# A change to a kernel

A Trainium2 kernel in Tile. Each change is traced through the code before it is run; then its result is given, and at the end why.

## The inputs

From the reference program:

~~~python
D_MODEL = 1024
BATCH = 1
SEQ = 512
DEPTH = 1
MLA_HEADS = 8
MLA_Q_RANK = 256
MLA_KV_RANK = 128
MLA_NOPE = 64
MLA_ROPE = 32
MLA_V = 64
ROPE_THETA = 10000.0
DSA_HEADS = 8
DSA_KV_HEADS = 2
DSA_HEAD_DIM = 64
IDX_HEADS = 8
IDX_DIM = 32
IDX_TOPK_MAX = 256
N_EXPERTS = 32
TOP_K = 4
D_EXPERT = D_MODEL
SWIGLU_ALPHA = 1.702
SWIGLU_LIMIT = 7.0
NORM_EPS = 1e-6
NEG_INF = -1e30
Q_BLOCK = 128
MOE_BLOCK = 128
MIX_WIDTH = MLA_HEADS * MLA_V + DSA_HEADS * DSA_HEAD_DIM
IN_SPLITS = (MLA_Q_RANK, MLA_KV_RANK, MLA_ROPE,
             DSA_HEADS * DSA_HEAD_DIM, DSA_KV_HEADS * DSA_HEAD_DIM, DSA_KV_HEADS * DSA_HEAD_DIM,
             IDX_HEADS * IDX_DIM, IDX_DIM, IDX_HEADS)
IN_WIDTH = sum(IN_SPLITS)
DEPTH_2 = 2
HEAD_DIM = 64
HGRN_WIDTH = D_MODEL // 4
HGRN_HEADS = HGRN_WIDTH // HEAD_DIM
HGRN_CHUNK = 64
FOURIER_WIDTH = D_MODEL // 4
FOURIER_GROUPS = FOURIER_WIDTH // HEAD_DIM
ATTN_WIDTH = D_MODEL // 2
ATTN_HEADS = ATTN_WIDTH // HEAD_DIM
D_FF = 4 * D_MODEL
def setup_inputs(seed=0):
    out = dict(first_inputs(seed))
    for name, value in second_inputs(seed + 1).items():
        if name != "x":
            out[name + "_2"] = value
    return out
def setup_inputs(seed=0):
    import zlib
    import numpy as np
    out = dict(_drawn_inputs(seed))
    spreads = {}
    factors = {'g_post_mix': 8.0,
     'g_pre_ffn': 3.311,
     'g_post_ffn': 8.0,
     'g_q_a': 8.0,
     'g_kv_a': 8.0,
     'b_router': 5.115,
     'b_mlp1': 8.0,
     'b_mlp2': 8.0,
     'attn_norm_w_2': 3.951,
     'hgrn_lower_bounds_2': 4.31,
     'final_norm_w_2': 2.705}
    for name, (base, spread) in spreads.items():
        noise = np.random.default_rng([zlib.crc32(name.encode()), seed]).standard_normal(out[name].shape)
        drawn = base * np.exp(spread * noise) if base else spread * noise
        out[name] = jnp.asarray(drawn.astype(out[name].dtype))
    for name, factor in factors.items():
        out[name] = (out[name] * factor).astype(out[name].dtype)
    return out
~~~

## The kernel

This version passes the check below. Parts that the changes do not touch are left out, as marked.

~~~python
import math
from contextlib import ExitStack
import numpy as np
import concourse.bass as bass
import concourse.tile as tile
from concourse import mybir
from concourse.bass import ds
F32 = mybir.dt.float32
F32R = mybir.dt.float32r
BF = mybir.dt.bfloat16
I32 = mybir.dt.int32
U8 = mybir.dt.uint8
AF = mybir.ActivationFunctionType
OP = mybir.AluOpType
AX = mybir.AxisListType
PSUM = bass.MemoryType.PSUM
DRAM = bass.MemoryType.DRAM
P = 128
S = 512
D = 1024
NT = S // P
KD = D // P
NE = 32
NB = 96
# ... lines 25 to 40 left out
    mult = np.zeros(d.shape)
# ... lines 42 to 63 left out
class K:
    def __init__(self, tc, A, out, dbg=None, upto=99):
        self.tc, self.nc, self.A, self.out, self.dbg, self.upto = tc, tc.nc, A, out, dbg or {}, upto
# ... lines 67 to 79 left out
        DVE = self.nc.vector
# ... lines 81 to 89 left out
        for _ in range(3):
# ... lines 91 to 100 left out
        return pool.tile([P, 4, 512], F32, name="raw")
# ... lines 102 to 110 left out
    def wsplit(self, hp, lp, raw, kt=4, engine=None):
        nk, n = raw.shape[1], raw.shape[2]
        h = hp.tile([P, kt, 512], F32R, name="whi")[:, :nk, :n]
        l = lp.tile([P, kt, 512], F32R, name="wlo")[:, :nk, :n]
        self.split(h, l, raw, engine)
        return h, l
    def build(self):
        tc = self.tc
        with ExitStack() as ctx:
            E = ctx.enter_context
            self.cp = E(tc.tile_pool(name="consts", bufs=1))
            self.dr = E(tc.tile_pool(name="dr", bufs=1, space=DRAM))
            self.sm = E(tc.tile_pool(name="small", bufs=2, reuse_waits="tile"))
            self.xs = self.cp.tile([P, NT, D], F32, name="xs")
            self.raw = E(tc.tile_pool(name="rawp", bufs=3, reuse_waits="tile"))
            self.rawx, self.nraw = None, 0
            with tc.tile_pool(name="cq", bufs=1, side="right", reuse_waits="tile") as self.cq:
                with tc.tile_pool(name="ps", bufs=1, space=PSUM) as self.ps:
                    self.first_block()
                self.hip = E(tc.tile_pool(name="hip", bufs=2, reuse_waits="tile"))
                self.lop = E(tc.tile_pool(name="lop", bufs=2, reuse_waits="tile"))
                if self.upto >= 2:
                    with tc.tile_pool(name="psm", bufs=1, space=PSUM) as self.ps:
                        self.moe()
                self.ps = E(tc.tile_pool(name="ps2", bufs=1, space=PSUM))
# ... lines 136 to 138 left out
    def pa(self, name="pa"):
        return self.ps.tile([P, 512], F32, name=name, tag="a", bufs=4)
    def pb(self, name="pb"):
        return self.ps.tile([P, 512], F32, name=name, tag="b", bufs=2)
    def py(self, name="py"):
        return self.ps.tile([P, 512], F32, name=name, tag="y", bufs=2)
    def first_block(self):
        nc, tc, A, cp, cq = self.nc, self.tc, self.A, self.cp, self.cq
        DVE, ACT, PE, POOL = nc.vector, nc.scalar, nc.tensor, nc.gpsimd
# ... lines 148 to 154 left out
        self.bhd = self.dr.tile([64, 2 * D], F32, name="bhd")
        self.gall = cq.tile([P, P], F32, name="gall")
        with tc.tile_pool(name="pjd", bufs=1, reuse_waits="tile") as pjd:
# ... lines 158 to 163 left out
            self.hip = c2.enter_context(tc.tile_pool(name="hi1", bufs=2, reuse_waits="tile"))
            self.lop = c2.enter_context(tc.tile_pool(name="lo1", bufs=2, reuse_waits="tile"))
# ... lines 166 to 170 left out
            self.ident = ident = cp.tile([P, P], F32, name="ident")
# ... lines 172 to 243 left out
            def chunk(cols):
                sp = [self.wsplit(self.hip, self.lop, self.wload(win, 4 * h, 4, cols)) for h in range(2)]
                return [(sp[k // 4][0][:, k % 4, :], sp[k // 4][1][:, k % 4, :]) for k in range(KD)]
            def mtile(ch, c0, n=P):
                pt = self.pa()
                for k in range(KD):
                    wh, wl = ch[k]
# ... lines 251 to 256 left out
            for t in range(NT):
                pt = self.pa()
                for k in range(KD):
                    wh, wl = ch[k]
# ... lines 261 to 265 left out
            with tc.tile_pool(name="pr", bufs=1, side="right", reuse_waits="tile") as pr:
# ... lines 267 to 271 left out
                pq = c4.enter_context(tc.tile_pool(name="pq", bufs=1, side="right", reuse_waits="tile"))
# ... lines 273 to 305 left out
                sel = self.index_scores(pq, qiT, kiT, cl, posk, dist, rest())
# ... lines 307 to 314 left out
    def modrow(self, w, nk=4):
        PE, ACT = self.nc.tensor, self.nc.scalar
        pm = self.pa()
        for g in range(0, KD, nk):
            o = g % 4
            wh, wl = self.wsplit(self.hip, self.lop, w[g // 4][:, o:o + nk, :], nk)
# ... lines 321 to 326 left out
    def constants_on_chip(self, tmp):
        nc, A, cp, cq = self.nc, self.A, self.cp, self.cq
        DVE, POOL = nc.vector, nc.gpsimd
# ... lines 330 to 349 left out
        self.trb = cq.tile([P, 2, P], BF, name="trb")
# ... lines 351 to 354 left out
        self.dmp = cq.tile([P, 2], F32, name="dmp")
        DVE.tensor_scalar(self.dmp[:, 0:1], self.ipf, float(S), None, OP.add)
        DVE.tensor_scalar(self.dmp[:, 1:2], self.dmp[:, 0:1], -1.0, None, OP.mult)
        self.eye2 = cq.tile([P, NE], F32, name="eye2")
        DVE.tensor_tensor(self.eye2, self.ident[:, 0:32], self.ident[:, 32:64], OP.add)
        self.mk = cq.tile([P, NT, NE], BF, name="mk")
        self.rk = cq.tile([P, NT, NE], F32, name="rk")
        self.vals = cq.tile([P, NT, NE, 6], BF, name="vals")
# ... lines 363 to 366 left out
    def rope_tables(self, tmp, posi, frq):
        nc, cp = self.nc, self.cp
        DVE, ACT, PE = nc.vector, nc.scalar, nc.tensor
        sm = self.sm
        pf = sm.tile([8, P], F32, name="pf", bufs=1)
        DVE.tensor_copy(pf, posi)
        pt = self.pb()
# ... lines 374 to 401 left out
    def attend(self, pool, units, scale, pump=None, lag=1):
        nc = self.nc
        DVE, ACT, PE = nc.vector, nc.scalar, nc.tensor
# ... lines 405 to 429 left out
        def stage_c(s):
# ... lines 431 to 435 left out
            nb = us[0]["n"] // P
# ... lines 437 to 454 left out
    def latent_inputs(self, pq, cl):
        nc, A, sm = self.nc, self.A, self.sm
        DVE, ACT, PE = nc.vector, nc.scalar, nc.tensor
# ... lines 458 to 475 left out
    def index_scores(self, pq, qiT, kiT, cl, posk, dist, beside):
        nc, sm, caus = self.nc, self.sm, self.caus
        DVE, ACT, PE = nc.vector, nc.scalar, nc.tensor
# ... lines 479 to 481 left out
        def topk():
            for i in range(NT - 1, 0, -1):
                n = (i + 1) * P
                w = work[:, woff[i]:woff[i] + n]
                for _ in range(16):
                    m8 = sm.tile([P, 8], F32, name="m8", bufs=2)
# ... lines 488 to 496 left out
        sel = topk()
# ... lines 498 to 517 left out
        for _ in beside:
            pass
        return sel
    def attention_m(self, k1, cl, ym, sel):
        nc, tc, A, cp = self.nc, self.tc, self.A, self.cp
        DVE, ACT, PE = nc.vector, nc.scalar, nc.tensor
        ident, caus, sm, clT, wkv = self.ident, self.caus, self.sm, self.clT, self.wkv
# ... lines 525 to 527 left out
        with ExitStack() as c:
# ... lines 529 to 531 left out
            self.hip = c.enter_context(tc.tile_pool(name="hi2", bufs=2, reuse_waits="tile"))
            self.lop = c.enter_context(tc.tile_pool(name="lo2", bufs=2, reuse_waits="tile"))
# ... lines 534 to 593 left out
            def prep(h):
                def f():
# ... lines 596 to 601 left out
                    pq = self.pa()
# ... lines 603 to 629 left out
    def attention_d(self, qd, kd, vd, ym, dist, modf):
        nc, tc, A, cp, cq, sm, xs = self.nc, self.tc, self.A, self.cp, self.cq, self.sm, self.xs
        DVE, ACT, PE = nc.vector, nc.scalar, nc.tensor
        ident = self.ident
        doff = [0, 128, 384, 768]
        order = list(range(NT - 1, -1, -1))
        trb, mk, rk, vals = self.trb, self.mk, self.rk, self.vals
        with ExitStack() as c:
            pa3, pw3, p3 = [c.enter_context(tc.tile_pool(name=n, bufs=1, reuse_waits="tile")) for n in ("pa3", "pw3", "p3")]
# ... lines 639 to 653 left out
            def weights(h, j):
                wh = pw3.tile([P, 4, 512], F32R, name=f"woh{j}")
                wl = pw3.tile([P, 4, 512], F32R, name=f"wol{j}")
# ... lines 657 to 662 left out
            def columns(src):
                yh = p3.tile([P, 4, P], F32R, name="yh", bufs=4)
                yl = p3.tile([P, 4, P], F32R, name="yl", bufs=4)
                self.split(yh, yl, src)
                return yh, yl
            def product(t, h, j, y):
                pt = self.pa()
                js = slice(512 * j, 512 * j + 512)
                wh, wl = ws[h, j]
                for k in range(4):
                    self.mm3(pt, y[0][:, k, :], y[1][:, k, :], wh[:, k, :], wl[:, k, :], k == 0, k == 3)
                if h:
                    DVE.tensor_tensor(mix[:, t, js], mix[:, t, js], pt, OP.add)
                    ss = sm.tile([P, 2], F32, name="ssm") if j == 0 else sums[t]
                    jk = p3.tile([P, 512], BF, name="jk")
                    ACT.activation(jk, mix[:, t, js], AF.Square, accum_out=ss[:, j:j + 1])
                    sums[t] = ss
                else:
                    ACT.copy(mix[:, t, js], pt)
            def total(ss):
                s1 = sm.tile([P, 1], F32, name="s1")
                DVE.tensor_tensor(s1, ss[:, 0:1], ss[:, 1:2], OP.add)
                return self.rsqrt_mean(sm, s1, D, 1)
            def finish(t):
                tm, x1 = mix[:, t, :], xs[:, t, :]
                rs = total(sums.pop(t))
                ss = sm.tile([P, 2], F32, name="ssm")
                for j in range(2):
# ... lines 691 to 693 left out
                    jk = p3.tile([P, 512], BF, name="jk")
                    ACT.activation(jk, x1[:, js], AF.Square, accum_out=ss[:, j:j + 1])
                later.append((steps[0] + 5, lambda: router(t, ss)))
            def biases():
                rows = [x.rearrange("e (q n) -> (e q) n", n=512) for x in (A["b_mlp1"][0], self.bhd[0:32, :], self.bhd[32:64, :])]
                for c0 in (0, 256):
                    cs = slice(c0, c0 + 256)
                    b = p3.tile([P, 256], F32, name="bl")
                    bt = p3.tile([P, 256], F32R, name="bt")
                    nc.sync.dma_start(b, rows[0][:, cs])
                    ACT.activation(bt, b, AF.Copy)
                    DVE.tensor_tensor(b, b, bt.bitcast(F32), OP.subtract)
                    nc.sync.dma_start(rows[1][:, cs], bt.bitcast(F32))
                    nc.sync.dma_start(rows[2][:, cs], b)
                    yield
            def beside():
                yield from weights(0, 0)
                ym_ = {}
                for t in order:
# ... lines 713 to 716 left out
                    if t == order[1]:
                        yield from weights(0, 1)
                yield from biases()
                one = p3.tile([1, P], F32, name="one")
                DVE.memset(one, 1.0)
                pt = self.pb()
                for k in range(KD):
                    PE.matmul(pt[0:1, :NE], self.mcol[:, k:k + 1], wr[:, k, :], start=k == 0, stop=k == KD - 1)
                shr = p3.tile([1, NE], F32, name="shr")
                DVE.tensor_copy(shr, pt[0:1, :NE])
                pt = self.pb()
                PE.matmul(pt[:, :NE], one, shr, start=True, stop=True)
                DVE.tensor_tensor(br, br, pt[:, :NE], OP.add)
                DVE.tensor_tensor(wr, wr, self.mcol[:, 8:16].unsqueeze(2).to_broadcast([P, KD, NE]), OP.mult)
                yield
                for nt, t in enumerate(order):
                    product(t, 0, 1, ym_.pop(t))
# ... lines 734 to 736 left out
                for nt, t in enumerate(order):
                    while done[0] < 8 * (nt + 1):
                        yield
                    y = columns(yd.pop(t).rearrange("p (k n) -> p k n", k=4))
# ... lines 741 to 749 left out
            def router(t, ss):
                hT = p3.tile([P, KD, P], F32, name="hT")
                pl = self.py()
                for g in range(2):
                    pt = self.pb()
                    for k in range(4):
                        kk = 4 * g + k
                        PE.transpose(pt[:, k * P:(k + 1) * P], xs[:, t, kk * P:(kk + 1) * P], ident)
                    ACT.copy(hT[:, 4 * g:4 * g + 4, :], pt.rearrange("p (k n) -> p k n", k=4))
                for k in range(KD):
                    PE.matmul(pl[:, :NE], hT[:, k, :], wr[:, k, :], start=k == 0, stop=k == KD - 1)
                rs = total(ss)
                lg = p3.tile([P, NE], F32, name="lg", bufs=2)
                DVE.scalar_tensor_tensor(lg, pl[:, :NE], rs, br, OP.mult, OP.add)
                m8 = p3.tile([P, 8], F32, name="rm8", bufs=2)
                DVE.max(out=m8, in_=lg)
                DVE.tensor_copy(m4[:, 0:TOPK], m8[:, 0:TOPK])
                mr = p3.tile([P, NE], F32, name="mr", bufs=2)
                DVE.match_replace(out=mr, in_to_replace=m4, in_values=lg, imm_value=REPL)
                DVE.tensor_tensor(mk[:, t, :], lg, mr, OP.is_gt)
                before = order[:order.index(t)]
                pr = self.py()
                for q, u in enumerate(before):
                    PE.matmul(pr[:, :NE], trb[:, 1, :], mk[:, u, :], start=q == 0, stop=False)
                PE.matmul(pr[:, :NE], trb[:, 0, :], mk[:, t, :], start=not before, stop=True)
                DVE.scalar_tensor_tensor(rk[:, t, :], pr[:, :NE], 1.0, mk[:, t, :], OP.add, OP.mult)
                tm = mix[:, t, :]
                DVE.scalar_tensor_tensor(tm, xs[:, t, :], rs, sc2, OP.mult, OP.mult)
                DVE.tensor_tensor(tm, tm, sh2, OP.add)
                nc.sync.dma_start(self.h2d[t * P:(t + 1) * P, :], tm)
                g = p3.tile([P, NE], F32, name="gm", bufs=2)
                n0 = sm.tile([P, 2], F32, name="n0")
                DVE.tensor_scalar(n0[:, 0:1], m8[:, 0:1], -1.0, None, OP.mult)
                ACT.activation(g, lg, AF.Exp, bias=n0[:, 0:1])
                DVE.tensor_tensor(g, g, mk[:, t, :], OP.mult)
                DVE.tensor_reduce(out=n0[:, 1:2], in_=g, axis=AX.X, op=OP.add)
                DVE.reciprocal(n0[:, 1:2], n0[:, 1:2])
                DVE.tensor_scalar(g, g, n0[:, 1:2], None, OP.mult)
                pt = self.pb()
                PE.transpose(pt[:NE, :P], g, ident)
                ACT.copy(self.gall[NE * t:NE * t + NE, :], pt[:NE, :P])
                for q in range(3):
                    v = vals[:, t, :, 3 + q:4 + q].rearrange("p e o -> p (e o)")
                    DVE.tensor_copy(v, g)
                    if q < 2:
                        DVE.tensor_tensor(g, g, v, OP.subtract)
            later, steps = [], [0]
            bg = beside()
            units = []
            for i in order:
                n = (i + 1) * P
                for h in range(8):
                    bt = {}
                    def prep(i=i, h=h, n=n, bt=bt):
                        if h == 0:
                            yd[i] = pa3.tile([P, S], F32, name="yd", bufs=2)
                        b = pa3.tile([P, S], F32, name="bias", bufs=3)
# ... lines 807 to 811 left out
                    units.append(dict(
                        n=n, score=score, mask=lambda n=n, bt=bt: bt["t"][:, :n], prep=prep,
                        value=lambda b, h=h: vd[:, b, (h // 4) * 64:(h // 4) * 64 + 64], ev=ACT.copy if i < 2 else DVE.tensor_copy,
                        out=lambda yp, i=i: ACT.copy(yd[i], yp)))
            def pump(n):
                done[0] = n
                steps[0] += 1
                next(bg, None)
                while later and later[0][0] <= steps[0]:
                    later.pop(0)[1]()
            self.attend(pa3, units, 0.125, pump, lag=2)
            for _ in bg:
                pump(32)
            for _, f in later:
                f()
        self.dump("x1a", xs.rearrange("p a b -> p (a b)"))
    def moe(self):
        nc, tc, A, cp, sm = self.nc, self.tc, self.A, self.cp, self.sm
        DVE, ACT, PE, POOL = nc.vector, nc.scalar, nc.tensor, nc.gpsimd
        ident, iof, ipf, trb, dmp, eye2 = self.ident, self.iof, self.ipf, self.trb, self.dmp, self.eye2
        mk, rk, vals = self.mk, self.rk, self.vals
        w1 = A["w_mlp1"][0]
        w2 = A["w_mlp2"][0]
        with ExitStack() as c:
            E = c.enter_context
            self.rawx = E(tc.tile_pool(name="rawy", bufs=2, reuse_waits="tile"))
            hips = [self.hip, self.hip, E(tc.tile_pool(name="hix", bufs=1, reuse_waits="tile"))]
            lops = [self.lop, self.lop, E(tc.tile_pool(name="lox", bufs=1, reuse_waits="tile"))]
            pm = E(tc.tile_pool(name="pm", bufs=1, reuse_waits="tile"))
            def wide_bank(name, banks):
                return self.ps.tile([P, 512 * banks], F32, name=name, tag=name)
# ... lines 843 to 848 left out
            raws, sp = {}, {}
            nxt = [0, 0]
            def load_to(i):
                while nxt[0] <= min(i, len(seq) - 1):
                    w, e, k = seq[nxt[0]]
                    v = self.rawtile().rearrange("p a b -> p (a b)")
                    if w == 1:
                        nc.sync.dma_start(v, w1[e][k * P:(k + 1) * P, :])
                    else:
                        nc.sync.dma_start(v.rearrange("p (k n) -> p k n", k=2),
                                          w2[e][k * P:(k + 2) * P, :].rearrange("(k p) n -> p k n", p=P))
                    raws[nxt[0]] = v.rearrange("p (a b) -> p a b", a=4)
                    nxt[0] += 1
            def split_to(i):
                while nxt[1] <= min(i, len(seq) - 1):
                    load_to(nxt[1])
                    sp[nxt[1]] = self.wsplit(hips[nxt[1] % 3], lops[nxt[1] % 3], raws.pop(nxt[1]))
                    nxt[1] += 1
            self.nraw = -1
            load_to(2)
# ... lines 869 to 895 stand in the diff
                pt = columns(src)
                for g in range(2):
                    gs = slice(4 * g, 4 * g + 4)
                    self.split(h[:, gs, :], l[:, gs, :], pt[:, g, :4 * NB].rearrange("p (k n) -> p k n", k=4))
                return h, l
            def columns(src):
                pt = wide_bank("b", 2).rearrange("p (g n) -> p g n", g=2)
                for k in range(KD):
                    PE.transpose(pt[:, k // 4, k % 4 * NB:(k % 4 + 1) * NB], src[:, k * P:(k + 1) * P], ident[:NB, :NB])
                return pt
            def swiglu(ph, act):
                v = ph.rearrange("p (f two) -> p f two", two=2)
                gl = pm.tile([P, D], F32, name="gl")[:NB, :]
                ln = pm.tile([P, D], F32, name="ln")[:NB, :]
                sg = pm.tile([P, D], F32, name="sg")[:NB, :]
                DVE.tensor_scalar(gl, v[:, :, 0], 7.0, None, OP.min)
                ACT.activation(sg, gl, AF.Sigmoid, scale=1.702)
                DVE.tensor_scalar(ln, v[:, :, 1], 7.0, -7.0, OP.min, OP.max)
                yield
                DVE.scalar_tensor_tensor(ln, ln, 1.0, gl, OP.add, OP.mult)
                yield
                DVE.tensor_tensor(act, ln, sg, OP.mult)
# ... lines 918 to 940 stand in the diff
                nn = 4 // kt
                for n in range(nn if sel is not None else 0):
                    PE.matmul(out[:, 512 * n:512 * n + 512], sel, bh[:, 512 * n:512 * n + 512], start=True, stop=False)
                for i in range(KD // kt):
                    split_to(pos + LA)
                    load_to(pos + 5)
                    between(i)
                    wh, wl = sp.pop(pos)
                    for k in range(kt):
                        kk = kt * i + k
                        for q, (x, w) in enumerate(((lh, wh), (lh, wl), (ll, wh))):
                            for n in range(nn):
                                PE.matmul(out[:, 512 * n:512 * n + 512], x[:, kk, :], w[:, nn * k + n, :],
                                          start=sel is None and kk + q == 0, stop=kk == KD - 1 and q == 2)
                    pos += 1
            def further_blocks():
                with tc.For_i(0, self.n_extra, 1) as it:
# ... lines 958 to 963 stand in the diff
                    DVE.tensor_tensor(eq, rk, eob, OP.mult)
                    rme = pm.tile([P, NT], F32, name="rme")
                    DVE.tensor_reduce(out=rme, in_=eq, axis=AX.X, op=OP.add)
                    DVE.tensor_scalar(rme, rme, ex[:, 1:2], 1.0, OP.subtract, OP.subtract)
                    vx = pm.tile([P, NT, 6], BF, name="vx")
                    DVE.tensor_copy(vx, vals[:, :, 0, :])
                    ve = pm.tile([P, NT, NE], F32, name="ve")
                    vr = pm.tile([P, NT, 1], F32, name="vr")
                    for q in range(3):
                        DVE.tensor_tensor(ve, vals[:, :, :, 3 + q:4 + q].rearrange("p t e o -> p t (e o)"), eob, OP.mult)
                        DVE.tensor_reduce(out=vr.rearrange("p t o -> p (t o)"), in_=ve, axis=AX.X, op=OP.add)
                        DVE.tensor_copy(vx[:, :, 3 + q:4 + q], vr)
# ... lines 976 to 982 stand in the diff
                    DVE.tensor_reduce(out=sc1, in_=eoh, axis=AX.X, op=OP.add)
                    DVE.tensor_copy(sel, sc1.to_broadcast([P, NB]))
                    wi = pm.tile([P, KD], F32, name="wi")
                    wii = pm.tile([P, 3, KD], I32, name="wii")
                    for k in range(KD):
                        DVE.tensor_scalar(wi[:, k:k + 1], ipf, float(k * P), None, OP.add)
                    DVE.tensor_scalar(ex[:, 0:1], ex[:, 0:1], float(D), None, OP.mult)
                    DVE.tensor_scalar(wi, wi, ex[:, 0:1], None, OP.add)
                    DVE.tensor_copy(wii[:, 2, :], wi)
# ... lines 992 to 1008 stand in the diff
                                    PE.matmul(outs[2 * c + n], xT[:, k, :], w[:, 512 * n:512 * n + 512], start=not bias and k == 0, stop=k == KD - 1)
                    def banks(t, n):
                        return [t[:, 512 * j:512 * j + 512] for j in range(n)]
                    tr(xg)
                    ph = wide_bank("ph", 4)[:NB, :]
                    dense(banks(ph, 4), w1.rearrange("e k (h n) -> (e k h) n", h=2), (0, 1), True)
                    for _ in swiglu(ph, act):
                        pass
# ... lines 1017 to 1027 stand in the diff
                if e < NE:
                    s = st[e]
                    s["act"] = pm.tile([P, D], F32, name="act", bufs=2)[:NB, :]
                    ph = wide_bank("ph", 4)[:NB, :]
                    def between(i):
# ... lines 1033 to 1041 stand in the diff
                    glu = swiglu(ph, s["act"])
                    next(glu)
                if e > 0:
# ... lines 1045 to 1053 stand in the diff
                        row = pm.tile([NB, 1], F32, name="row")
                        DVE.tensor_copy(row, s["isc"])
                        back = pm.tile([NB, NT, P], F32R, name="back")
                        for t in range(NT):
                            DVE.tensor_scalar(back[:, t, :], iof[:NB, :], float(t * P), row, OP.add, OP.is_equal)
                    gemm(py, s["aT"][0], s["aT"][1], None, 2, lambda i: next(glu, None))
                    if e == NE:
                        yh = pm.tile([NB, D], F32R, name="yh")
                        yl = pm.tile([NB, D], F32R, name="yl")
                        ACT.activation(yh, py, AF.Copy, scale=s["gate"])
                        DVE.scalar_tensor_tensor(yl, py, s["gate"], yh.bitcast(F32), OP.mult, OP.subtract)
                    else:
                        ACT.activation(yo, py, AF.Copy, scale=s["gate"])
                        POOL.indirect_dma_start(out=self.acc[:, :], out_offset=bass.IndirectOffsetOnAxis(ap=s["isc"][:, :1], axis=0),
                                                in_=yo, in_offset=None, compute_op=OP.add)
                for _ in glu:
                    pass
            ph, pt, py = wide_bank("ph", 4), wide_bank("b", 2), wide_bank("py", 2)
            tot = [ph[:, 0:D], ph[:, D:2 * D], pt, py]
            for t0 in (0, 2):
                for t in (t0, t0 + 1):
                    for h in range(2):
                        hs = slice(512 * h, 512 * h + 512)
                        i = PE.matmul(tot[t][:, hs], self.gall[NE * t:NE * t + NE, :], b2[NE * t:NE * t + NE, hs], start=True, stop=False)
                        if t0:
                            tc.keep_in_program_order(i)
                for t in (t0, t0 + 1):
                    for h in range(2):
                        hs = slice(512 * h, 512 * h + 512)
                        i = PE.matmul(tot[t][:, hs], ident, sums[t][:, hs], start=False, stop=False)
                        if t0:
                            tc.keep_in_program_order(i)
                for t in (t0, t0 + 1):
                    for h in range(2):
                        hs = slice(512 * h, 512 * h + 512)
                        for y in (yh, yl):
                            i = PE.matmul(tot[t][:, hs], back[:, t, :], y[:, hs], start=False, stop=y is yl)
                            if t0:
                                tc.keep_in_program_order(i)
            for t0 in (0, 2):
                ss = sm.tile([P, 2], F32, name="s4", bufs=2)
                for j in range(2):
                    jk = pm.tile([P, D], F32, name="sg")
                    ACT.activation(jk, tot[t0 + j], AF.Square, accum_out=ss[:, j:j + 1])
                    i = DVE.tensor_tensor(sums[t0 + j], tot[t0 + j], self.g2, OP.mult)
                    if t0:
                        tc.keep_in_program_order(i)
                rs = self.rsqrt_mean(sm, ss, D, 2)
# ... lines 1102 to 1104 left out
    def moe_norm(self):
# ... lines 1106 to 1109 left out
        with tc.tile_pool(name="n0", bufs=1, reuse_waits="tile") as n0:
            h, norm = self.normed(n0, None, 2)
            with tc.high_priority(offset=40):
# ... lines 1113 to 1116 left out
    def count_extra(self, pm, cnt):
        nc = self.nc
        DVE = nc.vector
        NX = S * TOPK // NB
        NJ = -(-S // NB) - 1
        th = pm.tile([P, NJ], F32, name="th")
        DVE.tensor_scalar(th, self.iof[:, 0:NJ], 1.0, float(NB), OP.add, OP.mult)
        gt = pm.tile([P, NE, NJ], F32, name="gt")
        DVE.tensor_tensor(gt, cnt.unsqueeze(2).to_broadcast([P, NE, NJ]), th.unsqueeze(1).to_broadcast([P, NE, NJ]), OP.is_gt)
        tot = pm.tile([P, 1], F32, name="tot")
        DVE.tensor_reduce(out=tot, in_=gt.rearrange("p e j -> p (e j)"), axis=AX.X, op=OP.add)
        nx = pm.tile([1, 1], I32, name="nx")
        DVE.tensor_copy(nx, tot[0:1, :])
        nb = pm.tile([P, NE], F32, name="nb")
        DVE.tensor_reduce(out=nb, in_=gt, axis=AX.X, op=OP.add)
        self.n_extra = nc.values_load(nx[0:1, 0:1], min_val=0, max_val=NX,
                                      skip_runtime_bounds_check_because="512 tokens times 4 choices fill at most 21 blocks of 96")
        return nb
    def extra_table(self, pm, nb, iof):
        DVE = self.nc.vector
        NX = S * TOPK // NB
        cum = [pm.tile([P, NE], F32, name=f"cum{j}") for j in range(2)]
        DVE.tensor_copy(cum[0], nb)
# ... lines 1140 to 1145 left out
        le = pm.tile([P, D], F32, name="sg")[:, :NX * NE].rearrange("p (x e) -> p x e", e=NE)
# ... lines 1147 to 1150 left out
        DVE.tensor_reduce(out=ex, in_=le, axis=AX.X, op=OP.add)
        DVE.tensor_copy(self.xtab[:, :, 0:1].rearrange("p x o -> p (x o)"), ex)
        DVE.tensor_tensor(le, le, nb.unsqueeze(1).to_broadcast([P, NX, NE]), OP.mult)
        DVE.tensor_reduce(out=ex, in_=le, axis=AX.X, op=OP.add)
# ... lines 1155 to 1165 left out
        DVE, ACT = nc.vector, nc.scalar
# ... lines 1167 to 1181 left out
    def normed(self, pool, w, bufs=1):
        nc, sm, xs = self.nc, self.sm, self.xs
        DVE, ACT, PE = nc.vector, nc.scalar, nc.tensor
# ... lines 1185 to 1226 left out
        hip, lop = pools or (self.hip, self.lop)
        raw = view(self.rawtile())
        self.nc.sync.dma_start(raw, src[r0 * P:(r0 + nk) * P, c0:c0 + n].rearrange("(k p) n -> p k n", p=P))
        h = view(hip.tile([P, 4, 512], F32R, name="whi"))
        l = view(lop.tile([P, 4, 512], F32R, name="wlo"))
# ... lines 1232 to 1270 left out
    def add_rows(self, c0, after=None):
        DVE, xs = self.nc.vector, self.xs
# ... lines 1273 to 1278 left out
    def mixers(self, layer, hh, hl):
        nc, tc, A, cp, sm = self.nc, self.tc, self.A, self.cp, self.sm
        DVE, ACT, PE = nc.vector, nc.scalar, nc.tensor
        ident = self.ident
        win = A["w_in_2"][layer]
        wout = A["w_out_2"][layer]
        with ExitStack() as c0_:
# ... lines 1286 to 1291 left out
            with tc.tile_pool(name="hg", bufs=1, reuse_waits="tile") as hg:
# ... lines 1293 to 1296 left out
    def project(self, layer, hg, hh, hl, win, qcT, kd, vc, gs, uu):
        nc = self.nc
        DVE, ACT, PE = nc.vector, nc.scalar, nc.tensor
        ident = self.ident
# ... lines 1301 to 1308 left out
        def gate(dst):
# ... lines 1310 to 1315 left out
        def silu_q(j, pt):
            sg = hg.tile([P, D], F32, name="pt", bufs=2)[:, :S]
            ACT.activation(sg, pt, AF.Sigmoid)
            DVE.tensor_tensor(qa[:, j, :], pt, sg, OP.mult)
        def rope(dst):
            def done(t, pt):
# ... lines 1322 to 1324 left out
                ab = hg.tile([P, D], F32, name="pt", bufs=2)
# ... lines 1326 to 1331 left out
                pq = self.pb()
# ... lines 1333 to 1343 left out
        def gate_u(t, pt):
            ACT.copy(uu[:, t, :], pt[:, 256:512])
            sg = hg.tile([P, D], F32, name="pt", bufs=2)[:, :256]
# ... lines 1347 to 1352 left out
        wh, wl = self.wide(win, 0, 256, 256, KD)
# ... lines 1354 to 1363 left out
        for _ in bg:
            pass
    def mix_attention(self, layer, wout, qcT, kd, vc, gs, uu, ctx):
        nc, tc, A, xs = self.nc, self.tc, self.A, self.xs
        DVE, ACT, PE, POOL = nc.vector, nc.scalar, nc.tensor, nc.gpsimd
        ident = self.ident
        pb = ctx.enter_context(tc.tile_pool(name="pb3", bufs=1, reuse_waits="tile"))
# ... lines 1371 to 1385 left out
        def beside():
# ... lines 1387 to 1397 left out
            sm = pb.tile([P, D], F32, name="xn", bufs=2)[:, :S].rearrange("p (t n) -> p t n", t=2)
# ... lines 1399 to 1467 left out
        self.attend(pb, units, 0.125, pump, lag=2)
        for _ in bg:
            pass
        return h
    def hgrn(self, pool, qa, ff, fb, vi, gs):
        nc, sm = self.nc, self.sm
        DVE, ACT, PE = nc.vector, nc.scalar, nc.tensor
        ss = sm.tile([P, 8], F32, name="hss", bufs=1)
        for j in range(2):
# ... lines 1477 to 1479 left out
            sf = pool.tile([P, S], F32, name="sf")
# ... lines 1481 to 1559 left out
            py = self.py("ho")
# ... lines 1561 to 1577 left out
    def mlp(self, layer, hh, hl):
        nc, tc, A, sm, xs = self.nc, self.tc, self.A, self.sm, self.xs
        DVE, ACT, PE = nc.vector, nc.scalar, nc.tensor
        up, down = A["w_up_2"][layer], A["w_down_2"][layer]
        with ExitStack() as c:
            E = c.enter_context
# ... lines 1584 to 1598 left out
            for b in range(4):
# ... lines 1600 to 1609 left out
                ps = [(1024 * b + 256 * q, done(q)) for q in range(4)]
                if b == 0:
                    self.cols_mm(hh, hl, up, ps[:2], 2)
                    ps = ps[2:]
# ... lines 1614 to 1641 left out
~~~

## The check

Each version is built for the chip and then run in the instruction-level simulator with its race detector on. The run must end, and the outputs must be finite and agree with the reference within bounds. A version can fail by a data race, a semaphore race, a deadlock, NaN or inf, wrong values, a read of memory that it has not written, or a refusal by the build. The simulator fills memory that was never written with NaN and refuses most reads of bytes that still belong to an earlier tile. Tile gives a tile its slot at its first write; tiles of one tag take their slots in the order in which the code first writes them, while other ready work may be reordered; a deadlock over slots is found when the kernel is built.

## Change 1, to the kernel above

~~~diff
--- before.py
+++ after.py
@@ -869,27 +869,33 @@
             def slots(oh, vcol):
                 pq = wide_bank("b", 2)
                 for t in range(NT):
-                    PE.matmul(pq[:NB, 0:6], oh[:, t, :], vcol(t), start=t == 0, stop=t == NT - 1)
+                    PE.matmul(pq[:NB, 0:3], oh[:, t, :], vcol(t)[:, 0:3], start=t == 0, stop=t == NT - 1)
                 ig = pm.tile([NB, 1], I32, name="ig", bufs=3)
-                f = pm.tile([NB, 6], F32, name="sf", bufs=2)
-                DVE.tensor_copy(f, pq[:NB, 0:6])
-                isc = pm.tile([NB, 1], I32, name="isc", bufs=5)
-                gate = pm.tile([NB, 1], F32, name="gate", bufs=5)
+                f = pm.tile([NB, 3], F32, name="sf", bufs=2)
+                DVE.tensor_copy(f, pq[:NB, 0:3])
                 DVE.tensor_tensor(ig, f[:, 0:1], f[:, 1:2], OP.add)
-                DVE.tensor_reduce(out=gate, in_=f[:, 3:6], axis=AX.X, op=OP.add)
-                DVE.tensor_scalar(f[:, 2:3], f[:, 2:3], dmp[:NB, 1:2], dmp[:NB, 0:1], OP.mult, OP.add)
-                DVE.scalar_tensor_tensor(isc, f[:, 0:1], f[:, 1:2], f[:, 2:3], OP.add, OP.add)
                 xg = pm.tile([P, D], F32, name="xg", bufs=2)[:NB, :]
                 POOL.indirect_dma_start(out=xg, out_offset=None, in_=self.h2d[:, :],
                                         in_offset=bass.IndirectOffsetOnAxis(ap=ig[:, :1], axis=0))
-                return xg, isc, gate
+                isc = pm.tile([NB, 1], I32, name="isc", bufs=5)
+                gate = pm.tile([NB, 1], F32, name="gate", bufs=5)
+                DVE.tensor_scalar(f[:, 2:3], f[:, 2:3], dmp[:NB, 1:2], dmp[:NB, 0:1], OP.mult, OP.add)
+                DVE.scalar_tensor_tensor(isc, f[:, 0:1], f[:, 1:2], f[:, 2:3], OP.add, OP.add)
+                def gates():
+                    for t in range(NT):
+                        PE.matmul(pq[:NB, 512:515], oh[:, t, :], vcol(t)[:, 3:6], start=t == 0, stop=t == NT - 1)
+                    DVE.tensor_reduce(out=gate, in_=pq[:NB, 512:515], axis=AX.X, op=OP.add)
+                return xg, isc, gate, gates
             def index(e):
                 oh = pm.tile([P, NT, NB], BF, name="oh", bufs=2)
                 DVE.tensor_tensor(oh, self.iof1[:, :NB].unsqueeze(1).to_broadcast([P, NT, NB]),
                                   rk[:, :, e:e + 1].to_broadcast([P, NT, NB]), OP.is_equal)
+                r = slots(oh, lambda t: vals[:, t, e, :])
                 sel = pm.tile([P, NB], F32R, name="sel", bufs=4)
                 ACT.activation(sel, eye2[:, e:e + 1].to_broadcast([P, NB]), AF.Copy)
-                return slots(oh, lambda t: vals[:, t, e, :]) + (sel,)
+                if e:
+                    r[3]()
+                return r + (sel,)
             def transposed(src, hname, nb):
                 h = pm.tile([P, KD, NB], F32R, name=hname + "h", bufs=nb)
                 l = pm.tile([P, KD, NB], F32R, name=hname + "l", bufs=nb)
@@ -918,23 +924,22 @@
             st = {}
             LA = 2
             eq = pm.tile([P, NT, NE], F32, name="eq")
+            with tc.high_priority(offset=60):
+                pr = self.ps.tile([P, 512], F32, name="py", tag="py")
+                for t in range(NT):
+                    PE.matmul(pr[:, :NE], trb[:, 1, :], mk[:, t, :], start=t == 0, stop=t == NT - 1)
+                st[0] = dict(zip(("xg", "isc", "gate", "gates", "sel"), index(0)))
+                cnt = pm.tile([P, NE], F32, name="cnt")
+                DVE.tensor_copy(cnt, pr[:, :NE])
+                nb = self.count_extra(pm, cnt)
             bh = pm.tile([P, 2 * D], F32R, name="bh")
-            bls = [pm.tile([P, D], F32, name="act", bufs=2) for _ in range(2)]
-            for j, bl in enumerate(bls):
-                nc.scalar.dma_start(bl[0:64, :], self.bhd[:, D * j:D * j + D])
-            b2 = pm.tile([P, D], F32, name="b2")
-            for t in range(NT):
-                nc.scalar.dma_start(b2[NE * t:NE * t + NE, :], A["b_mlp2"][0])
-            ACT.activation(bh[64:P, :], eye2[64:P, 0:1].to_broadcast([64, 2 * D]), AF.Copy)
-            for j, bl in enumerate(bls):
-                ACT.activation(bh[0:64, D * j:D * j + D], bl[0:64, :], AF.Copy)
-            st[0] = dict(zip(("xg", "isc", "gate", "sel"), index(0)))
-            pr = wide_bank("b", 2)
-            for t in range(NT):
-                PE.matmul(pr[:, :NE], trb[:, 1, :], mk[:, t, :], start=t == 0, stop=t == NT - 1)
-            cnt = pm.tile([P, NE], F32, name="cnt")
-            DVE.tensor_copy(cnt, pr[:, :NE])
-            nb = self.count_extra(pm, cnt)
+            def biases():
+                bls = [pm.tile([P, D], F32, name="act", bufs=2) for _ in range(2)]
+                for j, bl in enumerate(bls):
+                    nc.scalar.dma_start(bl[0:64, :], self.bhd[:, D * j:D * j + D])
+                ACT.activation(bh[64:P, :], eye2[64:P, 0:1].to_broadcast([64, 2 * D]), AF.Copy)
+                for j, bl in enumerate(bls):
+                    ACT.activation(bh[0:64, D * j:D * j + D], bl[0:64, :], AF.Copy)
             pos = 0
             def gemm(out, lh, ll, sel, kt, between):
                 nonlocal pos
@@ -958,6 +963,9 @@
                     self.extra_table(pm, nb, iof)
                     ex = pm.tile([P, 2], F32, name="ex")
                     DVE.tensor_copy(ex, self.xtab[:, ds(it, 1), :].rearrange("p a b -> p (a b)"))
+                    bx = [pm.tile([NE, D], F32, name="act", bufs=2) for _ in range(2)]
+                    for j in range(2):
+                        nc.scalar.dma_start(bx[j], A["b_mlp1"][0][:, D * j:D * j + D])
                     eoh = pm.tile([P, NE], F32, name="eoh")
                     DVE.tensor_scalar(eoh, iof[:, 0:NE], ex[:, 0:1], None, OP.is_equal)
                     eob = eoh.unsqueeze(1).to_broadcast([P, NT, NE])
@@ -976,7 +984,8 @@
                     oh = pm.tile([P, NT, NB], BF, name="oh", bufs=2)
                     DVE.tensor_tensor(oh, iof[:, :NB].unsqueeze(1).to_broadcast([P, NT, NB]),
                                       rme.unsqueeze(2).to_broadcast([P, NT, NB]), OP.is_equal)
-                    xg, isc, gate = slots(oh, lambda t: vx[:, t, :])
+                    xg, isc, gate, gates = slots(oh, lambda t: vx[:, t, :])
+                    gates()
                     sel = pm.tile([P, NB], F32, name="selx")
                     sc1 = pm.tile([P, 1], F32, name="sc1")
                     DVE.tensor_tensor(eoh, eoh, eye2, OP.mult)
@@ -992,17 +1001,17 @@
                     for h in range(2):
                         DVE.tensor_scalar(wii[:, h, :], wi, 2.0, float(h), OP.mult, OP.add)
                     xT = pm.tile([P, KD, NB], F32, name="xh", bufs=2)
-                    act = pm.tile([P, D], F32, name="act", bufs=2)[:NB, :]
+                    act = pm.tile([P, D], F32, name="gl")[:NB, :]
                     def tr(src):
                         pt = columns(src)
                         for g in range(2):
                             DVE.tensor_copy(xT[:, 4 * g:4 * g + 4, :], pt[:, g, :4 * NB].rearrange("p (k n) -> p k n", k=4))
                     def dense(outs, wrows, cols, bias):
                         for n, o in enumerate(outs if bias else ()):
-                            PE.matmul(o, sel, bh[:, 512 * n:512 * n + 512].bitcast(F32), start=True, stop=False)
+                            PE.matmul(o, sel[:NE, :], bx[n // 2][:, 512 * (n % 2):512 * (n % 2) + 512], start=True, stop=False)
                         for k in range(KD):
                             for c in range(len(outs) // 2):
-                                w = pm.tile([P, D], F32, name="gl")
+                                w = pm.tile([P, D], F32, name="yo", bufs=2)
                                 POOL.indirect_dma_start(out=w, out_offset=None, in_=wrows,
                                                         in_offset=bass.IndirectOffsetOnAxis(ap=wii[:, cols[c], k:k + 1], axis=0))
                                 for n in range(2):
@@ -1017,11 +1026,13 @@
                     tr(act)
                     py = wide_bank("py", 2)[:NB, :]
                     dense(banks(py, 2), w2.rearrange("e k n -> (e k) n"), (2,), False)
-                    yo = pm.tile([NB, D], F32, name="yo", bufs=2)
+                    yo = pm.tile([P, D], F32, name="yo", bufs=2)[:NB, :]
                     ACT.activation(yo, py, AF.Copy, scale=gate)
                     POOL.indirect_dma_start(out=self.acc[:, :], out_offset=bass.IndirectOffsetOnAxis(ap=isc[:, :1], axis=0),
                                             in_=yo, in_offset=None, compute_op=OP.add)
             further_blocks()
+            biases()
+            st[0]["gates"]()
             st[0]["x"] = transposed(st[0]["xg"], "x", 2)
             glu = iter(())
             for e in range(NE + 1):
@@ -1033,9 +1044,9 @@
                         if i == 2 and e > 0:
                             st[e - 1]["aT"] = transposed(st[e - 1]["act"], "a", 1)
                         if i == 0 and e == 0:
-                            st[1] = dict(zip(("xg", "isc", "gate", "sel"), index(1)))
+                            st[1] = dict(zip(("xg", "isc", "gate", "gates", "sel"), index(1)))
                         if i == 4 and e + 2 < NE:
-                            st[e + 2] = dict(zip(("xg", "isc", "gate", "sel"), index(e + 2)))
+                            st[e + 2] = dict(zip(("xg", "isc", "gate", "gates", "sel"), index(e + 2)))
                         if i == 6 and e + 1 < NE:
                             st[e + 1]["x"] = transposed(st[e + 1]["xg"], "x", 2)
                     gemm(ph, s["x"][0], s["x"][1], s["sel"], 1, between)
@@ -1045,9 +1056,12 @@
                     if e == NE:
                         st[e - 1]["aT"] = transposed(st[e - 1]["act"], "a", 1)
                     s = st.pop(e - 1)
-                    yo = pm.tile([NB, D], F32, name="yo", bufs=2)
+                    yo = pm.tile([P, D], F32, name="yo", bufs=2)[:NB, :]
                     py = wide_bank("py", 2)[:NB, :]
                     if e == NE:
+                        b2 = pm.tile([P, D], F32, name="b2")
+                        for t in range(NT):
+                            nc.sync.dma_start(b2[NE * t:NE * t + NE, :], A["b_mlp2"][0])
                         sums = [pm.tile([P, D], F32, name=n, bufs=b) for n, b in (("xg", 2), ("xg", 2), ("gl", 1), ("ln", 1))]
                         for t in range(NT):
                             nc.sync.dma_start(sums[t], self.acc[t * P:(t + 1) * P, :])
~~~

### Trace

1. The hunks, in the diff's order.
   - `slots`: the index matmuls shrink to `pq[:NB, 0:3]`, and `f` to three columns. The gather moves ahead of the `isc` arithmetic. The gate matmuls go into a closure `gates` that writes `pq[:NB, 512:515]` and reduces it into `gate`.
   - `index`: `sel` comes after `slots`, `gates` is called at once only `if e:`, and the return has five entries.
   - Prologue: a `high_priority` block with `pr` in tag `py`, then `index(0)` and `count_extra`. The bias loads into `bh` move into `biases()`. `b2` leaves.
   - `further_blocks`: new `bx` tiles (tag `act`), `gates()` called at once, `act` moved to tag `gl`, `w` moved to tag `yo`, and the bias matmul now over `sel[:NE, :]`.
   - After the loop: `biases()`, then `st[0]["gates"]()`.
   - Main loop: zip names extended, and `yo` allocated as `[P, D]`.
   - End: `b2` allocated and loaded at `e == NE` on the sync queue.

2. Tuples. `slots` returns `xg, isc, gate, gates`, and `index` appends `sel`. The zip has `"xg", "isc", "gate", "gates", "sel"`, five against five, and `r[3]` is `gates`. Inside the loop, `xg, isc, gate, gates = slots(...)` unpacks four. This closes.

3. PSUM columns. `pq` is `wide_bank("b", 2)`, 1024 fp32 or two banks. Columns 0:3 lie in bank 0 and columns 512:515 in bank 1. The Trainium skill's PSUM page says that a first matmul clears written-bits for its own 2 KiB bank only, so the second group with `start=t == 0` does not disturb the first. Each group is four matmuls, started at t=0 and stopped at t=3. The VectorE reduce has one PSUM input and an SBUF output. The values are legal and the same as before: the sum of the three gate parts.

4. Lifetime of `pq` for expert 0. Which accesses does it have? In `index(0)`: four matmuls into 0:3 and `DVE.tensor_copy(f, pq[:NB, 0:3])`. Then `if e:` is false for e=0, so `gates` does not run there. Its next accesses are in `st[0]["gates"]()`, printed after `further_blocks()` and `biases()`: four matmuls into 512:515 and a reduce. A tile's release depends on all of its accessors, so this tile holds its slot until that reduce.

5. How many slots does tag `b` have? `wide_bank` is `self.ps.tile([P, 512 * banks], F32, name=name, tag=name)` without `bufs`, in the pool `tc.tile_pool(name="psm", bufs=1, space=PSUM)`. So there is one slot of two banks. The other tags are `ph` with 4 banks and `py` with 2. 4 + 2 + 2 = 8 banks, the whole of PSUM, so no second slot exists.

6. Who takes tag `b` between the two halves? Inside `with tc.For_i(0, self.n_extra, 1)`, `slots(oh, lambda t: vx[:, t, :])` calls `wide_bank("b", 2)` and its first matmul writes it. Then `tr(xg)` calls `columns`, another `wide_bank("b", 2)`, and so does `tr(act)`. Each needs the single slot. The loop body is traced and built whatever `n_extra` is at run time, because the count is a register value.

7. Can the scheduler move expert 0's gate matmuls ahead of the loop? They stand after the loop in the code. Tiles of one tag are first written in code order. The first write of the loop's `b` tile waits for the release of expert 0's `pq`. That release waits for the reduce after the loop, and the loop must finish before the reduce. Expert 0's `gate` is first written by that reduce, after the loop's `gate` in the code, so the order of the first writes of tag `gate` keeps the reduce behind the loop block; `tc.high_priority(offset=60)` covers only the instructions inside its `with`, where `gates` is not called. The circle is: loop's `pq` → release of the old `pq` → `gates()` → end of loop → loop's `pq`.

8. Is the circle avoided by the old code's shape? There all six columns were written and copied to `f` inside `slots`, so `pq` was free before the next tile. The old `pr` also used `b` after that copy. The new form splits the accessors across the loop. For e ≥ 1, `gates` runs inside `index`, before the next `columns`, so only e=0 is affected.

9. Tag `oh`, two slots. Expert 0's `oh` is read by the same late `gates`. The loop's `oh` takes the other slot and is released inside the body. `index(1)` comes after `st[0]["gates"]()`. No further circle here.

10. `gate` for expert 0 gets its slot at its first write, after the loop. The loop's `gate` is first written earlier and read by `ACT.activation(yo, py, AF.Copy, scale=gate)`. There are five slots, so this tag does not run short; only the order of its first writes counts, as in step 7.

11. Tag `gl`, one slot, in the loop. `act` is declared before `swiglu` but first written by `DVE.tensor_tensor(act, ln, sg, OP.mult)`. The inner `gl` is read last by `DVE.scalar_tensor_tensor(ln, ln, 1.0, gl, ...)`, which comes before that write. The slot is free in time because it is given at first write. This closes.

12. Tag `yo`, two slots, with `w` tiles rotating. Each is read by its two matmuls and released, then `yo` follows. Tag `act`: two `bx` tiles are read by the four bias matmuls and released before `biases()` takes two slots. This closes.

13. Bias operand. `eye2` has ones at rows e and 32+e, so `sel[:NE, :]` holds the row e selector, and `bx` holds 32 rows of `b_mlp1`. The contraction is 32 rows and fp32 by fp32. `bx[n // 2]` with `512 * (n % 2)` covers n=0..3 as columns 0, 512, 1024 and 1536. Correct.

14. `bh` is written by `biases()` before the first `gemm` reads it. `b2` is written in four groups of 32 rows before its matmuls. `pr` in tag `py` is released after the copy to `cnt`. All close.

15. Weighing. Every data path checked gives the old values, and the only fault is in slot order: expert 0's `pq` stays live over a loop that needs the single `b` slot. It does not depend on timing, and it would be met while the kernel is built. The forecast is a deadlock over PSUM slots.

Verdict before the run: it deadlocks (chance of passing: 7 in 100).

### Result

The version deadlocked.

~~~text
DeadlockException: Deadlock detected!
Tile whi_4181 (needed by I-4183, InstActivation from kernel.py::72) is waiting for a slot of tag 'whi' (without tag= or offset=, a tile's tag is its name) of pool 'hip' (bufs=2); all of that tag's slots are held by whi_4125, whi_4129.
Tile whi_4217 (needed by I-4219, InstActivation from kernel.py::72) is waiting for a slot of tag 'whi' (without tag= or offset=, a tile's tag is its name) of pool 'hix' (bufs=1); all of that tag's slots are held by whi_4133.
Tile raw_4221 (needed by I-4222, InstDMACopy from kernel.py::856) is waiting for a slot of tag 'raw' (without tag= or offset=, a tile's tag is its name) of pool 'rawy' (bufs=2); all of that tag's slots are held by raw_4137, raw_4139.
Tile sel_4766 (needed by I-4767, InstActivation from kernel.py::895) is waiting for a slot of tag 'sel' (without tag= or offset=, a tile's tag is its name) of pool 'pm' (bufs=4); all of that tag's slots are held by sel_3779, sel_4162, sel_4260, sel_4474.
Tile b_3863 (needed by I-3801, BassTileLoopBlock from kernel.py::962) is waiting for a slot of tag 'b' (without tag= or offset=, a tile's tag is its name) of pool 'psm' (bufs=1); all of that tag's slots are held by b_3762.
Tile raw_4283 (needed by I-4284, InstDMACopy from kernel.py::856) is waiting for a slot of tag 'raw' (without tag= or offset=, a tile's tag is its name) of pool 'rawp' (bufs=3); all of that tag's slots are held by raw_4141, raw_4185, raw_4203.
If the tiles on a line above must be live at the same time, raise bufs= for their tag or give some of them another tag.
  line 1652, in kernel: with tile.TileContext(nc) as tc:
~~~

## Trying a fix

Steps 4 to 7 found it: loop block I-3801 needs b_3863 while b_3762, expert 0's pq, holds psm's only b slot until its late gates(). The other waits follow. That call goes before further_blocks(); biases() can stay after it.

~~~diff
--- before.py
+++ after.py
@@ -1031,7 +1031,7 @@
                     POOL.indirect_dma_start(out=self.acc[:, :], out_offset=bass.IndirectOffsetOnAxis(ap=isc[:, :1], axis=0),
                                             in_=yo, in_offset=None, compute_op=OP.add)
+            st[0]["gates"]()
             further_blocks()
             biases()
-            st[0]["gates"]()
             st[0]["x"] = transposed(st[0]["xg"], "x", 2)
             glu = iter(())
~~~

All accesses of expert 0's pq now stand before the loop, so its b slot is released before the loop's first pq needs it. The gate tile lives across the loop beside the loop's own, two of five slots, and isc already does so. oh is released earlier. PSUM stays at eight banks. The remaining risk is a fault hidden by the deadlock, in the new act, gl and yo slots or in the high-priority block. Chance of passing: 88 in 100.

The patched version passed the check.

The pass confirms that the circle over the single `b` slot is gone and that no further deadlock was hidden behind it; the patched version was not run on a chip. The patch cures the fault. It gives up deferring expert 0's gate matmuls and reduce past the loop; they still follow the high-priority block. Keeping them after the loop could be done with a fresh PSUM tile there, of tag `b` for instance, which these lines allow.

## Why change 1 failed

The rule that decides the case is Tile's release rule, by which a tile is freed only after all its accessors. It meets the code's single slot: `wide_bank` passes no `bufs` and the pool `psm` has `bufs=1`. Before the change, one copy inside `slots` was the last use of `pq`, so the slot was free before the loop block asked for it.

On a chip. The build stops while the instructions are being ordered, so no program exists and nothing reaches a chip.

The trace in hindsight. The forecast of a deadlock over PSUM slots was right. Steps 4 to 7 decided it, and the message confirms that expert 0's `pq` holds the single `b` slot that the loop block needs.

Step 7 leans on the builder not moving expert 0's reduce across the loop block, and the result bears that out for this kernel. The failing build stopped before it could test the clearances in steps 9 to 14. The patched version passed with those lines in place, except that expert 0's gates now stand before the loop. The slots of the loop body are tested by the build, but its values, as in step 13, only if `self.n_extra` was above zero in the run, which nothing printed shows.

To carry over. When a change defers part of a tile's use past a loop, in PSUM or in SBUF, count the slots of that tag and check whether the loop body allocates it too. Where the held tile leaves the loop body too few slots and the deferred use is not reordered ahead of the loop, that use can be ended before the loop or go to its own tile after it, or the tag can get another slot, or one of the tiles another tag with room.
